# A change to a kernel

A Trainium2 kernel in Tile. Each change is traced through the code before it is run; then its result is given, and at the end why.

## The inputs

From the reference program:

~~~python
D_MODEL = 1024
BATCH = 1
SEQ = 512
DEPTH = 2
N_MIXERS = 3
POOL_WINDOWS = (2, 4, 8, 16)
POOL_GROUPS = len(POOL_WINDOWS)
POOL_GROUP_DIM = D_MODEL // POOL_GROUPS
SGU_CHUNK = 128
SGU_WIDTH = D_MODEL
SGU_HEAD_DIM = 128
SGU_HEADS = SGU_WIDTH // SGU_HEAD_DIM
MLA_HEADS = 16
MLA_Q_LORA = 256
MLA_KV_LORA = 128
MLA_NOPE = 128
MLA_ROPE = 64
MLA_V = 128
ROPE_THETA = 10000.0
Q_BLOCK = 128
D_FF = 4 * D_MODEL
RMS_EPS = 1e-6
LN_EPS = 1e-5
MAX_POS_OFFSET = 4096
N_POOL_LAYERS = len(range(0, DEPTH, N_MIXERS))
N_SGU_LAYERS = len(range(1, DEPTH, N_MIXERS))
N_MLA_LAYERS = len(range(2, DEPTH, N_MIXERS))
kernel_name = 'hybrid_pool_sgu_mla_decoder'
~~~

The reference program's inputs, by name, type and shape:

~~~text
x: float32 [1, 512, 1024]
c: float32 [1, 1024]
positions: int32 [1, 512]
ada_w: float32 [2, 1024, 6144]
ada_b: float32 [2, 6144]
norm_mix_g: float32 [2, 1024]
norm_mlp_g: float32 [2, 1024]
pool_w: float32 [1, 4, 256, 256]
pool_scale: float32 [1, 1024]
sgu_w_in: float32 [1, 1024, 2048]
sgu_ln_g: float32 [1, 1024]
sgu_ln_b: float32 [1, 1024]
sgu_w_s: float32 [1, 8, 128, 128]
sgu_b_s: float32 [1, 8, 128]
sgu_w_out: float32 [1, 1024, 1024]
mla_w_dq_dkv: float32 [0, 1024, 448]
mla_q_norm_g: float32 [0, 256]
mla_kv_norm_g: float32 [0, 128]
mla_w_uq: float32 [0, 256, 3072]
mla_w_ukv: float32 [0, 128, 4096]
mla_w_o: float32 [0, 2048, 1024]
mlp_w1: float32 [2, 1024, 4096]
mlp_w2: float32 [2, 4096, 1024]
final_g: float32 [1024]
~~~

## The kernel

This version passes the check below.

~~~python
from contextlib import ExitStack
import concourse.bass as bass
import concourse.tile as tile
from concourse import mybir
from concourse._compat import with_exitstack
F32 = mybir.dt.float32
F32R = mybir.dt.float32r
AF = mybir.ActivationFunctionType
ALU = mybir.AluOpType
PSUM = bass.MemoryType.PSUM
PE = mybir.EngineType.PE
P = 128
D = 1024
S = 512
KD = D // P
NT = S // P
HEADS = 8
RMS_EPS = 1e-6
LN_EPS = 1e-5
SWEEP = 7
V_C, V_ADAB, V_MIX, V_MLP, V_N = 0, 8, 104, 120, 136
def c_sc(n, k):
    return 24 * n + 2 * k
def c_sh(n, k):
    return 24 * n + 2 * k + 1
def c_g(n, k):
    return 24 * n + 16 + k
@with_exitstack
def decoder_kernel(ctx: ExitStack, tc: tile.TileContext, xtok, vecs, rows, fgrow, ada0, adag, ada1, pool_w, w1s, w1, w2, w_v, w_u, w_o, wsT, lnp, bs, out):
    nc = tc.nc
    V, A, G, T = nc.vector, nc.scalar, nc.gpsimd, nc.tensor
    ctx.enter_context(tc.manual_schedule(engines={PE}))
    cp = ctx.enter_context(tc.tile_pool(name="cp", bufs=1))
    w4 = ctx.enter_context(tc.tile_pool(name="w4", bufs=3))
    wts = ctx.enter_context(tc.tile_pool(name="wts", bufs=5))
    sm = ctx.enter_context(tc.tile_pool(name="sm", bufs=3))
    ps = ctx.enter_context(tc.tile_pool(name="ps", bufs=4, space=PSUM))
    xz = ctx.enter_context(tc.tile_pool(name="xz", bufs=4, space=PSUM))
    ALL = slice(None)
    def f32(t):
        return t.bitcast(F32)
    def bank(name, pool=None):
        pool = pool or ps
        return pool.tile([P, S], F32, name=name, tag="mm" if pool is ps else "xz")
    vec = cp.tile([P, V_N], F32, name="vec")
    nc.sync.dma_start(vec, vecs)
    ones = cp.tile([P, P], F32, name="ones")
    V.memset(ones, 1.0)
    ident = cp.tile([P, P], F32, name="ident")
    G.memset(ident, 0.0)
    G.affine_select(out=ident, in_=ident, compare_op=ALU.not_equal, fill=1.0, base=0, pattern=[[-1, P]], channel_multiplier=1)
    mhalf = cp.tile([P, 4], F32, name="mhalf")
    G.memset(mhalf, -0.5)
    cb = cp.tile([P, D], F32, name="cb")
    mods = [cp.tile([P, 48], F32, name=f"mods{i}") for i in range(2)]
    scl = [[cp.tile([P, KD], F32, name=f"scl{i}{n}") for n in range(2)] for i in range(2)]
    x = cp.tile([P, NT, D], F32, name="x")
    hh = cp.tile([P, KD, S], F32R, name="hh")
    hl = cp.tile([P, KD, S], F32R, name="hl")
    gb = cp.tile([P, D], F32, name="gb")
    def mod(i, c):
        return mods[i][:, c : c + 1]
    def raw4(src):
        r = w4.tile([P, D], F32, name="raw", tag="w4")
        nc.sync.dma_start(r, src)
        return r
    def split(r):
        h = wts.tile([P, D], F32R, name="wh", tag="wh")
        l = wts.tile([P, D], F32R, name="wl", tag="wl")
        A.activation(h, r, AF.Copy)
        V.tensor_tensor(l, r, f32(h), ALU.subtract)
        return h, l
    def cut(hl_, *ix):
        return hl_[0][ix], hl_[1][ix]
    def mm3(o, w, m, first, last, **kw):
        (wh, wl), (mh, ml) = w, m
        T.matmul(o, wl, mh, start=first, stop=False, **kw)
        T.matmul(o, wh, ml, start=False, stop=False, **kw)
        T.matmul(o, wh, mh, start=False, stop=last, **kw)
    def finish_mods(i, b, pm):
        V.tensor_tensor(mods[i][:, 2 * b : 2 * b + 2], pm, vec[:, V_ADAB + 48 * i + 2 * b : V_ADAB + 48 * i + 2 * b + 2], ALU.add)
        n, q = divmod(b, 12)
        if q < 8:
            g0 = (V_MIX, V_MLP)[n] + 8 * i + q
            V.scalar_tensor_tensor(scl[i][n][:, q : q + 1], mod(i, 2 * b), 1.0, vec[:, g0 : g0 + 1], ALU.add, ALU.mult)
    pmv = {}
    def ada_tile(i, t, src, get):
        r = get()
        nc.sync.dma_start(r, src)
        b, j = divmod(t, 2)
        if j == 0:
            pmv[i, b] = sm.tile([P, 2], F32, name="pmv", tag="pmv")
        V.scalar_tensor_tensor(r, r, 1.0, cb, ALU.mult, ALU.mult, accum_out=pmv[i, b][:, j : j + 1])
        if j == 1:
            finish_mods(i, b, pmv.pop((i, b)))
    def get4():
        return w4.tile([P, D], F32, name="ada", tag="w4")
    def spread_cols(cols):
        dg = w4.tile([P, KD, P], F32, name="dg", tag="w4")
        for k in range(KD):
            G.tensor_scalar(dg[:, k], ident, cols[:, k : k + 1], None, ALU.mult)
        for n in range(2):
            po = bank("pb")
            T.matmul(po, ones, dg[:, 4 * n : 4 * n + 4], start=True, stop=True)
            A.activation(gb[:, S * n : S * n + S], po, AF.Copy)
    def rsqrt(src, mul, eps, n):
        v = sm.tile([P, n], F32, name="rv", tag=f"rv{n}")
        V.tensor_scalar(v, src, mul, eps, ALU.mult, ALU.add)
        r = sm.tile([P, n], F32, name="rr", tag=f"rr{n}")
        G.tensor_tensor(r, v, mhalf[:, 0:n], ALU.pow)
        t = sm.tile([P, n], F32, name="rt", tag=f"rt{n}")
        V.scalar_tensor_tensor(t, v, -0.5, r, ALU.mult, ALU.mult)
        V.tensor_tensor(t, t, r, ALU.mult)
        V.scalar_tensor_tensor(r, t, 1.5, r, ALU.add, ALU.mult)
        return r
    with tc.tile_pool(name="st", bufs=1) as st, tc.tile_pool(name="st2", bufs=2) as st2:
        row = st.tile([P, 3 * D], F32, name="row")
        nc.sync.dma_start(row[0:1], rows)
        for t in range(NT):
            nc.sync.dma_start(x[:, t], xtok[t])
        W = P + 16
        edge = st.tile([P, 16], F32, name="edge")
        for t in range(16):
            G.memset(edge[:, t : t + 1], 1.0 / (t + 1))
        band = []
        for g in range(4):
            win = 2 << g
            pm = st.tile([P, 2, W], F32, name=f"band{g}")
            G.memset(pm, 1.0 / win)
            G.tensor_copy(pm[:, 0, : win - 1], edge[:, : win - 1])
            for n in range(2):
                m = pm[:, n]
                G.affine_select(out=m, in_=m, compare_op=ALU.is_ge, fill=0.0, base=0, pattern=[[1, W]], channel_multiplier=-1)
                G.affine_select(out=m, in_=m, compare_op=ALU.is_ge, fill=0.0, base=win - 1, pattern=[[-1, W]], channel_multiplier=1)
                G.tensor_tensor(m[:, 0:P], m[:, 0:P], ident, ALU.subtract)
            band.append(pm)
        ca = st.tile([P, KD], F32, name="ca")
        A.activation(ca, vec[:, V_C : V_C + KD], AF.Silu)
        for n in range(2):
            pc = bank("pc")
            T.matmul(pc, ones[0:1, :], row[0:1, S * n : S * n + S], start=True, stop=True)
            A.activation(cb[:, S * n : S * n + S], pc, AF.Silu)
        cab = st.tile([P, KD, P], F32, name="cab")
        for k in range(KD):
            A.activation(cab[:, k], ones, AF.Copy, scale=ca[:, k : k + 1])
        psb = st.tile([P, D], F32, name="psb")
        for n in range(2):
            pc = bank("pc")
            T.matmul(pc, ones[0:1, :], row[0:1, 2 * D + S * n : 2 * D + S * n + S], start=True, stop=True)
            A.activation(psb[:, S * n : S * n + S], pc, AF.Copy)
        slots = [(w4, "w4")] * 3 + [(wts, "wh"), (wts, "wl")] * 5
        nslot = [0]
        def get_any():
            pool, tag = slots[nslot[0] % len(slots)]
            nslot[0] += 1
            return pool.tile([P, D], F32, name="ada", tag=tag)
        def ada(n, k):
            for j in range(2):
                ada_tile(0, 24 * n + 2 * k + j, ada0[16 * n + 2 * k + j], get_any)
        ss = cp.tile([P, NT], F32, name="ss")
        sq = st.tile([P, D], F32, name="sq")
        for t in range(NT):
            A.activation(sq, x[:, t], AF.Square, accum_out=ss[:, t : t + 1])
        rt = rsqrt(ss, 1.0 / D, RMS_EPS, NT)
        xn = [st.tile([P, D], F32, name=f"xn{t}") for t in range(NT)]
        for t in range(NT):
            A.activation(xn[t], x[:, t], AF.Copy, scale=rt[:, t : t + 1])
        pw = st.tile([P, KD, 256], F32, name="pw")
        b0 = st.tile([P, KD], F32, name="b0")
        xf = st.tile([P, KD, S], F32, name="xf")
        ssg = st.tile([P, NT, 4], F32, name="ssg")
        def window(k):
            po = bank("pq")
            c = slice(P * k, P * k + P)
            for t in range(NT):
                n = P if t == NT - 1 else W
                T.matmul(po[:, P * t : P * t + n], xn[t][:, c], band[k // 2][:, 1 if t else 0, 0:n], start=(t == 0), stop=(t == NT - 1), skip_group_check=True)
            return po
        def gains(g):
            po = bank("pg")
            for j in range(2):
                r = get_any().rearrange("p (k c) -> p k c", k=KD)
                nc.sync.dma_start(r, adag[2 * g + j])
                o = po[:, P * j : P * j + P]
                for k in range(KD):
                    T.matmul(o, cab[:, k], r[:, k], start=(k == 0), stop=False)
                c0 = D + 256 * g + P * j
                T.matmul(o, ones[0:1, :], row[0:1, c0 : c0 + P], start=False, stop=True)
            gp = st2.tile([P, 256], F32, name="gp", tag="gp")
            V.tensor_tensor(gp, po[:, 0:256], psb[:, 256 * g : 256 * g + 256], ALU.mult)
            c = slice(2 * g, 2 * g + 2)
            V.tensor_tensor(pw[:, c], pw[:, c], gp.unsqueeze(1).to_broadcast([P, 2, 256]), ALU.mult)
        def group(g):
            win = 2 << g
            ks = 2 * g, 2 * g + 1
            bg, sh = b0[:, 2 * g : 2 * g + 2], mods[0][:, 4 * g + 1 : 4 * g + 4 : 2]
            V.tensor_scalar(bg, sh, float(win), 1.0 / win, ALU.mult, ALU.mult)
            V.tensor_tensor(bg, bg, sh, ALU.subtract)
            pd = []
            for k in ks:
                p = st2.tile([P, S], F32, name="pd", tag=f"pd{k % 2}")
                A.activation(p, win_of.pop(k), AF.Identity, bias=b0[:, k : k + 1], scale=scl[0][0][:, k : k + 1])
                pd.append(p)
            po = [bank("po", xz) for _ in range(NT)]
            for j in range(2):
                for t in range(NT):
                    T.matmul(po[t][:, 0:256], pd[j][:, P * t : P * t + P], pw[:, 2 * g + j], start=(j == 0), stop=(j == 1))
            c = slice(256 * g, 256 * g + 256)
            for t in range(NT):
                V.tensor_tensor(x[:, t, c], x[:, t, c], po[t][:, 0:256], ALU.add)
                A.activation(sq[:, 0:256], x[:, t, c], AF.Square, accum_out=ssg[:, t, g : g + 1])
        def feature_major(g):
            for k in (2 * g, 2 * g + 1):
                px = bank("px")
                for t in range(NT):
                    T.transpose(px[:, P * t : P * t + P], x[:, t, P * k : P * k + P], ident)
                A.activation(xf[:, k], px, AF.Copy)
        win_of = {}
        for g in range(4):
            ada(0, 2 * g)
            ada(0, 2 * g + 1)
            if g == 0:
                nc.sync.dma_start(pw, pool_w)
            for k in (2 * g, 2 * g + 1):
                win_of[k] = window(k)
            gains(g)
            if g:
                feature_major(g - 1)
            group(g)
        feature_major(3)
        s4 = cp.tile([P, NT], F32, name="s4")
        V.tensor_reduce(s4, ssg, mybir.AxisListType.X, ALU.add)
        r4 = rsqrt(s4, 1.0 / D, RMS_EPS, NT)
        diag = st.tile([P, NT, P], F32, name="diag")
        V.tensor_tensor(diag, ident.unsqueeze(1).to_broadcast([P, NT, P]), r4.unsqueeze(2).to_broadcast([P, NT, P]), ALU.mult)
        rb = bank("rb", xz)
        T.matmul(rb, ones, diag, start=True, stop=True)
        def norm_fm(k):
            t = st2.tile([P, S], F32, name="ht", tag="ht")
            V.scalar_tensor_tensor(t, xf[:, k], scl[0][1][:, k : k + 1], rb, ALU.mult, ALU.mult)
            A.activation(hh[:, k], t, AF.Identity, bias=mod(0, c_sh(1, k)))
            V.scalar_tensor_tensor(hl[:, k], t, mod(0, c_sh(1, k)), f32(hh[:, k]), ALU.add, ALU.subtract)
        def sweep_w(k):
            r = w4.tile([P, D], F32, name="raw", tag="w4")
            nc.sync.dma_start(r[:, 0 : P * SWEEP], w1s[k])
            h = wts.tile([P, D], F32R, name="wh", tag="wh")
            l = wts.tile([P, D], F32R, name="wl", tag="wl")
            c = slice(0, P * SWEEP)
            A.activation(h[:, c], r[:, c], AF.Copy)
            V.tensor_tensor(l[:, c], r[:, c], f32(h)[:, c], ALU.subtract)
            return h, l
        sweep = [bank("po") for _ in range(4)] + [bank("po", xz) for _ in range(SWEEP - 4)]
        for k in range(KD):
            ada(1, k)
            wk = sweep_w(k)
            norm_fm(k)
            for f in range(SWEEP):
                mm3(sweep[f], cut(wk, ALL, slice(P * f, P * f + P)), (hh[:, k], hl[:, k]), k == 0, k == KD - 1)
    def mlp(i, first, extra, last):
        with (
            tc.tile_pool(name="gq", bufs=3) as gq,
            tc.tile_pool(name="su", bufs=1) as su,
            tc.tile_pool(name="op", bufs=2) as op,
            tc.tile_pool(name="w2p", bufs=3) as w2p,
            tc.tile_pool(name="yp", bufs=1) as yp,
        ):
            y = yp.tile([P, NT, D], F32, name="y")
            g = {}
            def put(f, po):
                c, q = divmod(f, 8)
                j, p = divmod(q, 4)
                if p == 0:
                    g[c, j] = gq.tile([P, 4, S], F32, name="g", tag="g")
                t = g[c, j][:, p]
                A.activation(t, po, AF.Relu)
                A.activation(t, t, AF.Square)
            def quad(c, r, j):
                return g[c, j].rearrange("p a (h r t) -> p a h r t", h=2, r=2)[:, :, :, r]
            def f_prep(u):
                c, f = u
                return split(raw4(w1[i, 8 * c + f]))
            def f_run(u, w):
                c, f = u
                po = bank("po")
                wv = w[0].rearrange("p (k c) -> p k c", k=KD), w[1].rearrange("p (k c) -> p k c", k=KD)
                for k in range(KD):
                    mm3(po, cut(wv, ALL, k), (hh[:, k], hl[:, k]), k == 0, k == KD - 1)
                put(8 * c + f, po)
            held = {}
            def b_of(c, r, n):
                t = w2p.tile([P, 4, S], F32, name="b", tag="b")
                nc.sync.dma_start(t, w2[i, c, r, n])
                return t
            def p_prep(u):
                c, m = u
                H = held
                def s_tile(name):
                    return su.tile([P, 4, 2, P], F32, name=name, tag=name)
                if m == 1:
                    wb = H["b11"] = b_of(c, 0, 0)
                    a = quad(c, 0, 0)
                elif m == 5:
                    H["b12"] = b_of(c, 0, 1)
                    wb = H["t"] = H.pop("b11")
                    V.tensor_tensor(wb, H["b12"], wb, ALU.subtract)
                    a = H["s"] = s_tile("s")
                    V.tensor_tensor(a, quad(c, 1, 0), quad(c, 1, 1), ALU.add)
                elif m == 6:
                    H["b22"] = b_of(c, 1, 1)
                    wb = H["t"]
                    V.tensor_tensor(wb, H["b22"], wb, ALU.subtract)
                    a = H["s"]
                    V.tensor_tensor(a, a, quad(c, 0, 0), ALU.subtract)
                    H["u"] = s_tile("u")
                    V.tensor_tensor(H["u"], quad(c, 0, 0), quad(c, 1, 0), ALU.subtract)
                elif m == 3:
                    wb = H["b22"]
                    a = H["s"]
                    V.tensor_tensor(a, quad(c, 0, 1), a, ALU.subtract)
                elif m == 7:
                    wb = H.pop("b12")
                    V.tensor_tensor(wb, H.pop("b22"), wb, ALU.subtract)
                    a = H.pop("u")
                    H.pop("s")
                elif m == 2:
                    wb = H["b21"] = b_of(c, 1, 0)
                    a = quad(c, 0, 1)
                else:
                    wb = H.pop("t")
                    V.tensor_tensor(wb, H.pop("b21"), wb, ALU.subtract)
                    a = quad(c, 1, 1)
                oh = op.tile([P, 4, 2, P], F32R, name="oh", tag="oh")
                ol = op.tile([P, 4, 2, P], F32R, name="ol", tag="ol")
                A.activation(oh, a, AF.Copy)
                V.tensor_tensor(ol, a, f32(oh), ALU.subtract)
                w = [split(wb[:, 2 * q : 2 * q + 2].rearrange("p a b -> p (a b)")) for q in range(2)]
                return (oh, ol), w
            X, Z = {}, {}
            TAKES = {1: (0, 0), 5: (1, 1), 6: (0, 1), 3: (0, 1), 7: (1, 1), 2: (0, 0), 4: (1, 0)}
            LAST = {2: (0, 0), 3: (0, 1), 7: (1, 1), 4: (1, 0)}
            seen = set()
            def p_run(u, ready, halves=(0, 1)):
                c, m = u
                o, w = ready
                banks = X if m in (1, 6, 7, 4) else Z
                first, fin = m in (1, 5, 2), m in (4, 3, 2)
                if first:
                    for hf in halves:
                        banks[hf] = bank("pm", xz)
                for p in range(4):
                    wv = cut(w[p // 2], ALL, slice(S * (p % 2), S * (p % 2) + S))
                    for hf in halves:
                        mm3(banks[hf], cut(o, ALL, p, hf), wv, first and p == 0, fin and p == 3, skip_group_check=True)
                for hf in halves:
                    r, dh = TAKES[m]
                    t = 2 * hf + r
                    yt = y[:, t, S * dh : S * dh + S]
                    if (t, dh) in seen:
                        V.tensor_tensor(yt, yt, banks[hf], ALU.add)
                    else:
                        seen.add((t, dh))
                        A.activation(yt, banks[hf], AF.Copy)
                    if c == 3 and LAST.get(m) == (r, dh):
                        last(t, dh, yt)
            done = first(put)
            units = [("f", (0, f)) for f in range(done, 8)]
            for c in range(4):
                fs = [("f", (c + 1, f)) for f in range(8)] if c < 3 else []
                units += fs[0:2]
                fs = fs[2:]
                for m in (1, 5, 6, 3, 7, 2, 4):
                    units.append(("p", (c, m)))
                    if fs:
                        units.append(fs.pop(0))
            prep = {"f": f_prep, "p": p_prep}
            ready = {}
            extra = list(extra)
            due, at = len(extra) / (len(units) - 6), 0
            for n, (kind, u) in enumerate(units):
                for m in range(n, min(n + 3, len(units))):
                    if m not in ready:
                        ready[m] = prep[units[m][0]](units[m][1])
                while at < len(extra) and at < due * (n + 1):
                    extra[at]()
                    at += 1
                if kind == "f":
                    f_run(u, ready[n])
                elif n < len(units) - 2:
                    p_run(u, ready[n])
                elif n == len(units) - 2:
                    for hf in range(2):
                        for k in (n, n + 1):
                            p_run(units[k][1], ready[k], (hf,))
    sums = {}
    def gated(t, dh, src):
        tmp = sm.tile([P, S], F32, name="tmp", tag="tmp")
        c = slice(S * dh, S * dh + S)
        V.tensor_tensor(tmp, src, gb[:, c], ALU.mult)
        V.tensor_tensor(x[:, t, c], x[:, t, c], tmp, ALU.add)
        if t not in sums:
            sums[t] = sm.tile([P, 2], F32, name="sums", tag=f"sums{t}", bufs=1)
        A.activation(tmp, x[:, t, c], AF.Square, accum_out=sums[t][:, dh : dh + 1])
    def rms(t):
        s = sums.pop(t)
        s1 = sm.tile([P, 1], F32, name="s1", tag="s1")
        V.tensor_tensor(s1, s[:, 0:1], s[:, 1:2], ALU.add)
        return rsqrt(s1, 1.0 / D, RMS_EPS, 1)
    def normed(hf, i, n):
        xs = []
        for r in range(2):
            t = w4.tile([P, D], F32, name="xs", tag="w4")
            A.activation(t, x[:, 2 * hf + r], AF.Copy, scale=rms(2 * hf + r))
            xs.append(t)
        c = slice(256 * hf, 256 * hf + 256)
        for k in range(0, KD, 2):
            px = bank("px")
            for q in range(2):
                for r in range(2):
                    T.transpose(px[:, 256 * q + P * r : 256 * q + P * r + P], xs[r][:, P * (k + q) : P * (k + q) + P], ident)
            tt = sm.tile([P, 2, 256], F32, name="tt", tag="tmp")
            for q in range(2):
                a, b = scl[i][n][:, k + q : k + q + 1], mod(i, c_sh(n, k + q))
                if q:
                    A.activation(tt[:, q], px[:, 256:512], AF.Identity, bias=b, scale=a)
                else:
                    V.tensor_scalar(tt[:, q], px[:, 0:256], a, b, ALU.mult, ALU.add)
            A.activation(hh[:, k : k + 2, c], tt, AF.Copy)
            V.tensor_tensor(hl[:, k : k + 2, c], tt, f32(hh[:, k : k + 2, c]), ALU.subtract)
    def first0(put):
        for f in range(SWEEP):
            put(f, sweep[f])
        return SWEEP
    ex = [lambda q=q: ada_tile(0, 40 + q, ada1[q], get4) for q in range(8)]
    ex += [lambda: spread_cols(mods[0][:, c_g(1, 0) : c_g(1, 0) + KD])]
    ex += [lambda q=q: ada_tile(1, q, ada1[8 + q], get4) for q in range(24)]
    mlp(0, first0, ex, gated)
    tok = [slice(P * t, P * t + P) for t in range(NT)]
    def blocks(src):
        w = [split(raw4(src[q].rearrange("p a b -> p (a b)"))) for q in range(4)]
        return lambda k: cut(w[k // 2], ALL, slice(S * (k % 2), S * (k % 2) + S))
    with (
        tc.tile_pool(name="vp", bufs=1) as vp,
        tc.tile_pool(name="up", bufs=8) as up,
        tc.tile_pool(name="gp", bufs=8) as gp,
    ):
        vt = [vp.tile([P, 2, S], F32, name=f"v{t}") for t in range(NT)]
        lnt = vp.tile([P, 2, D], F32, name="lnt")
        wb = vp.tile([P, 2, HEADS, P], F32, name="wsbs")
        nc.sync.dma_start(lnt, lnp.rearrange("(o a b) -> o a b", o=1, a=2).to_broadcast([P, 2, D]))
        nc.sync.dma_start(wb[:, 0], wsT)
        nc.sync.dma_start(wb[:, 1], bs.rearrange("(o a b) -> o a b", o=1, a=HEADS).to_broadcast([P, HEADS, P]))
        G.affine_select(
            out=wb[:, 0], in_=wb[:, 0], compare_op=ALU.is_ge, fill=0.0, base=0, pattern=[[0, HEADS], [1, P]], channel_multiplier=-1
        )
        for ch in range(2):
            wv = blocks(w_v[ch])
            for hf in range(2):
                if ch == 0:
                    normed(hf, 1, 0)
                ts = (2 * hf, 2 * hf + 1)
                pos = {t: bank("po", xz) for t in ts}
                for k in range(KD):
                    for t in ts:
                        mm3(pos[t], (hh[:, k, tok[t]], hl[:, k, tok[t]]), wv(k), k == 0, k == KD - 1)
                for t in ts:
                    A.activation(vt[t][:, ch], pos[t], AF.Gelu)
        for t in range(NT):
            v = vt[t]
            stt = sm.tile([P, 2, V.BN_STATS_DIM], F32, name="stt", tag="stt")
            for ch in range(2):
                V.bn_stats(stt[:, ch, :], v[:, ch])
            ag = sm.tile([P, V.BN_AGGR_DIM], F32, name="ag", tag="ag")
            V.bn_aggr(ag, stt)
            r = rsqrt(ag[:, 1:2], 1.0, LN_EPS, 1)
            V.tensor_scalar(v, v, ag[:, 0:1], r, ALU.subtract, ALU.mult)
            for n, op in ((0, ALU.mult), (1, ALU.add)):
                V.tensor_tensor(v, v, lnt[:, n].rearrange("p (a b) -> p a b", a=2), op)
        u, gt, wu = {}, {}, {}
        ex = [lambda: spread_cols(mods[1][:, c_g(0, 0) : c_g(0, 0) + KD])]
        ex += [lambda q=q: ada_tile(1, q, ada1[8 + q], get4) for q in range(24, 40)]
        def do_u(n):
            for q in range(n, min(n + 2, KD)):
                if q not in wu:
                    wu[q] = split(raw4(w_u[q]))
            po = bank("po")
            wv = wu[n][0].rearrange("p (k c) -> p k c", k=KD), wu[n][1].rearrange("p (k c) -> p k c", k=KD)
            for k in range(KD):
                mm3(po, cut(wv, ALL, k), (hh[:, k], hl[:, k]), k == 0, k == KD - 1)
            u[n] = up.tile([P, S], F32, name="u", tag="u")
            A.activation(u[n], po, AF.Gelu)
            for _ in range(3):
                if ex:
                    ex.pop(0)()
        def do_mix(hd):
            po = bank("po", xz)
            ch, c0 = hd // 4, P * (hd % 4)
            for t in range(NT):
                T.matmul(po[:, tok[t]], vt[t][:, ch, c0 : c0 + P], wb[:, 0, hd], start=True, stop=True)
            p4 = po.rearrange("p (a b) -> p a b", a=4)
            V.tensor_tensor(p4, p4, wb[:, 1, hd, :].unsqueeze(1).to_broadcast([P, 4, P]), ALU.add)
            V.tensor_tensor(u[hd], po, u[hd], ALU.mult)
            h = gp.tile([P, S], F32R, name="gth", tag="gth")
            l = gp.tile([P, S], F32R, name="gtl", tag="gtl")
            A.activation(h, u[hd], AF.Copy)
            V.tensor_tensor(l, u[hd], f32(h), ALU.subtract)
            gt[hd] = h, l
        for op in "u0 u1 u2 u3 m0 u4 m1 m2 u5 m3 m4 u6 m5 u7 m6 m7".split():
            (do_u if op[0] == "u" else do_mix)(int(op[1]))
        for dh in range(2):
            wo = blocks(w_o[dh])
            for t in range(NT):
                po = bank("po", xz)
                for k in range(KD):
                    mm3(po, cut(gt[k], ALL, tok[t]), wo(k), k == 0, k == KD - 1)
                gated(t, dh, po)
    def first1(put):
        n = 4
        wf = [split(raw4(w1[1, f])) for f in range(n)]
        wf = [(h.rearrange("p (k c) -> p k c", k=KD), l.rearrange("p (k c) -> p k c", k=KD)) for h, l in wf]
        pos = [bank("po", xz) for _ in range(n)]
        for hf in range(2):
            normed(hf, 1, 1)
            c = slice(256 * hf, 256 * hf + 256)
            for k in range(KD):
                for f in range(n):
                    mm3(pos[f][:, c], cut(wf[f], ALL, k), (hh[:, k, c], hl[:, k, c]), k == 0, k == KD - 1)
        for f in range(n):
            put(f, pos[f])
        return n
    fgb = []
    def load_fg():
        fgb.append(w4.tile([P, D], F32, name="fgb", tag="w4"))
        nc.sync.dma_start(fgb[0], fgrow.rearrange("(o a) -> o a", o=1).to_broadcast([P, D]))
    ex = [lambda q=q: ada_tile(1, 40 + q, ada1[48 + q], get4) for q in range(8)]
    ex += [lambda: spread_cols(mods[1][:, c_g(1, 0) : c_g(1, 0) + KD]), load_fg]
    def last1(t, dh, yt):
        gated(t, dh, yt)
        if dh == 0:
            r = rms(t)
            for n in range(2):
                c = slice(S * n, S * n + S)
                V.scalar_tensor_tensor(x[:, t, c], x[:, t, c], r, fgb[0][:, c], ALU.mult, ALU.mult)
                nc.sync.dma_start(out[t, :, n], x[:, t, c])
    mlp(1, first1, ex, last1)
def _ada_columns():
    tiles = []
    for n in range(2):
        sh, sc, g = (8 * (3 * n + m) for m in range(3))
        for k in range(KD):
            tiles += [sc + k, sh + k]
        tiles += [g + k for k in range(KD)]
    return tiles
def _lay_out(inp):
    import numpy as np
    def f(name):
        return np.asarray(inp[name], dtype=np.float32)
    def cols(v):
        return v.reshape(-1, P).T
    def fmajor(w, ct):
        return w.reshape(KD, P, -1, ct).transpose(2, 1, 0, 3).reshape(-1, P, KD * ct)
    def halves(w):
        return w.reshape(4, 2, P, 2, S).transpose(3, 0, 2, 1, 4)
    order = _ada_columns()
    d = {}
    d["xtok"] = f("x")[0].reshape(NT, P, D)
    adab = f("ada_b").reshape(2, 48, P)[:, order]
    d["vecs"] = np.concatenate([cols(v) for v in (f("c"), adab, f("norm_mix_g"), f("norm_mlp_g"))], axis=1)
    d["rows"] = np.concatenate([f("c")[0], adab[0, 16:24].reshape(-1), f("pool_scale")[0]])[None]
    d["fgrow"] = f("final_g")
    aw = f("ada_w").reshape(2, D, 48, P)[:, :, order]
    v0 = aw[0].transpose(1, 2, 0)
    d["ada0"] = np.concatenate([v0[0:16], v0[24:40]])
    d["adag"] = aw[0][:, 16:24].reshape(KD, P, 8, P).transpose(2, 1, 0, 3)
    d["ada1"] = np.concatenate([v0[40:48], aw[1].transpose(1, 2, 0)])
    d["pool_w"] = f("pool_w")[0].reshape(8, P, 256).transpose(1, 0, 2)
    w1 = f("mlp_w1")
    d["w1s"] = w1[0].reshape(KD, P, -1)[:, :, 0 : P * SWEEP]
    d["w1"] = np.stack([fmajor(w, P) for w in w1])
    d["w2"] = f("mlp_w2").reshape(2, 4, 2, 4, P, 2, S).transpose(0, 1, 2, 5, 4, 3, 6)
    win = f("sgu_w_in")[0]
    d["w_v"] = halves(win[:, D:])
    d["w_u"] = fmajor(win[:, :D], P)
    d["w_o"] = halves(f("sgu_w_out")[0])
    d["wsT"] = f("sgu_w_s")[0].transpose(2, 0, 1)
    d["lnp"] = np.concatenate([f("sgu_ln_g")[0], f("sgu_ln_b")[0]])
    d["bs"] = f("sgu_b_s")[0].reshape(-1)
    return {k: np.ascontiguousarray(v) for k, v in d.items()}
def kernel(**inputs):
    import concourse.bacc as _bacc
    from concourse.bass_utils import run_bass_kernel_spmd as _run
    nc = _bacc.Bacc("TRN2", target_bir_lowering=False, num_devices=1)
    arrays, args = {}, []
    for name, a in _lay_out(inputs).items():
        arrays[f"in_{name}"] = a
        args.append(nc.dram_tensor(f"in_{name}", a.shape, mybir.dt.from_np(a.dtype), kind="ExternalInput").ap())
    args.append(nc.dram_tensor("out_0", (4, P, 2, S), F32, kind="ExternalOutput").ap())
    with tile.TileContext(nc) as tc:
        decoder_kernel(tc, *args)
    r = _run(nc, [arrays], core_ids=[0])
    o = r.results[0]["out_0"]
    return o.reshape(1, S, D)
~~~

## The check

Each version is built for the chip and then run in the instruction-level simulator with its race detector on. The run must end, and the outputs must be finite and agree with the reference within bounds. A version can fail by a data race, a semaphore race, a deadlock, NaN or inf, wrong values, a read of memory that it has not written, or a refusal by the build. The simulator fills memory that was never written with NaN and refuses most reads of bytes that still belong to an earlier tile. Tile gives a tile its slot at its first write; tiles of one tag take their slots in the order in which the code first writes them, while other ready work may be reordered; a deadlock over slots is found when the kernel is built.

## Change 1, to the kernel above

~~~diff
--- before.py
+++ after.py
@@ -18,6 +18,8 @@
 RMS_EPS = 1e-6
 LN_EPS = 1e-5
 SWEEP = 7
+LATE = 5
+PAD = 16
 V_C, V_ADAB, V_MIX, V_MLP, V_N = 0, 8, 104, 120, 136
 def c_sc(n, k):
     return 24 * n + 2 * k
@@ -26,7 +28,7 @@
 def c_g(n, k):
     return 24 * n + 16 + k
 @with_exitstack
-def decoder_kernel(ctx: ExitStack, tc: tile.TileContext, xtok, vecs, rows, fgrow, ada0, adag, ada1, pool_w, w1s, w1, w2, w_v, w_u, w_o, wsT, lnp, bs, out):
+def decoder_kernel(ctx: ExitStack, tc: tile.TileContext, xtok, vecs, rows, fgrow, ada0, adag, ada1, pool_w, w1s, w1, w2, w2e, w_v, w_u, w_o, wsT, lnp, bs, out):
     nc = tc.nc
     V, A, G, T = nc.vector, nc.scalar, nc.gpsimd, nc.tensor
     ctx.enter_context(tc.manual_schedule(engines={PE}))
@@ -37,6 +39,7 @@
     ps = ctx.enter_context(tc.tile_pool(name="ps", bufs=4, space=PSUM))
     xz = ctx.enter_context(tc.tile_pool(name="xz", bufs=4, space=PSUM))
     ALL = slice(None)
+    tok = [slice(P * t, P * t + P) for t in range(NT)]
     def f32(t):
         return t.bitcast(F32)
     def bank(name, pool=None):
@@ -64,9 +67,12 @@
         r = w4.tile([P, D], F32, name="raw", tag="w4")
         nc.sync.dma_start(r, src)
         return r
+    def wtile(tag, dt=F32R):
+        return wts.tile([P, D + PAD], dt, name=tag, tag=tag)[:, 0:D]
+    def wpair():
+        return wtile("wh"), wtile("wl")
     def split(r):
-        h = wts.tile([P, D], F32R, name="wh", tag="wh")
-        l = wts.tile([P, D], F32R, name="wl", tag="wl")
+        h, l = wpair()
         A.activation(h, r, AF.Copy)
         V.tensor_tensor(l, r, f32(h), ALU.subtract)
         return h, l
@@ -153,7 +159,7 @@
         def get_any():
             pool, tag = slots[nslot[0] % len(slots)]
             nslot[0] += 1
-            return pool.tile([P, D], F32, name="ada", tag=tag)
+            return pool.tile([P, D], F32, name="ada", tag=tag) if pool is w4 else wtile(tag, F32)
         def ada(n, k):
             for j in range(2):
                 ada_tile(0, 24 * n + 2 * k + j, ada0[16 * n + 2 * k + j], get_any)
@@ -177,7 +183,7 @@
                 T.matmul(po[:, P * t : P * t + n], xn[t][:, c], band[k // 2][:, 1 if t else 0, 0:n], start=(t == 0), stop=(t == NT - 1), skip_group_check=True)
             return po
         def gains(g):
-            po = bank("pg")
+            po = bank("pg", xz)
             for j in range(2):
                 r = get_any().rearrange("p (k c) -> p k c", k=KD)
                 nc.sync.dma_start(r, adag[2 * g + j])
@@ -190,44 +196,44 @@
             V.tensor_tensor(gp, po[:, 0:256], psb[:, 256 * g : 256 * g + 256], ALU.mult)
             c = slice(2 * g, 2 * g + 2)
             V.tensor_tensor(pw[:, c], pw[:, c], gp.unsqueeze(1).to_broadcast([P, 2, 256]), ALU.mult)
-        def group(g):
+        pds = {}
+        def pooled(g):
             win = 2 << g
-            ks = 2 * g, 2 * g + 1
             bg, sh = b0[:, 2 * g : 2 * g + 2], mods[0][:, 4 * g + 1 : 4 * g + 4 : 2]
             V.tensor_scalar(bg, sh, float(win), 1.0 / win, ALU.mult, ALU.mult)
             V.tensor_tensor(bg, bg, sh, ALU.subtract)
-            pd = []
-            for k in ks:
-                p = st2.tile([P, S], F32, name="pd", tag=f"pd{k % 2}")
-                A.activation(p, win_of.pop(k), AF.Identity, bias=b0[:, k : k + 1], scale=scl[0][0][:, k : k + 1])
-                pd.append(p)
-            po = [bank("po", xz) for _ in range(NT)]
-            for j in range(2):
-                for t in range(NT):
-                    T.matmul(po[t][:, 0:256], pd[j][:, P * t : P * t + P], pw[:, 2 * g + j], start=(j == 0), stop=(j == 1))
+            for k in (2 * g, 2 * g + 1):
+                pds[k] = st2.tile([P, S], F32, name="pd", tag=f"pd{k % 2}")
+                A.activation(pds[k], window(k), AF.Identity, bias=b0[:, k : k + 1], scale=scl[0][0][:, k : k + 1])
+        def group(g):
             c = slice(256 * g, 256 * g + 256)
-            for t in range(NT):
-                V.tensor_tensor(x[:, t, c], x[:, t, c], po[t][:, 0:256], ALU.add)
-                A.activation(sq[:, 0:256], x[:, t, c], AF.Square, accum_out=ssg[:, t, g : g + 1])
+            for h in range(2):
+                po = bank("po", xz).rearrange("p (t c) -> p t c", t=2)
+                for q in range(2):
+                    t = 2 * h + q
+                    for j in range(2):
+                        T.matmul(po[:, q], pds[2 * g + j][:, P * t : P * t + P], pw[:, 2 * g + j], start=(j == 0), stop=(j == 1))
+                V.tensor_tensor(x[:, 2 * h : 2 * h + 2, c], x[:, 2 * h : 2 * h + 2, c], po, ALU.add)
+                for t in (2 * h, 2 * h + 1):
+                    A.activation(sq[:, 0:256], x[:, t, c], AF.Square, accum_out=ssg[:, t, g : g + 1])
         def feature_major(g):
             for k in (2 * g, 2 * g + 1):
                 px = bank("px")
                 for t in range(NT):
                     T.transpose(px[:, P * t : P * t + P], x[:, t, P * k : P * k + P], ident)
                 A.activation(xf[:, k], px, AF.Copy)
-        win_of = {}
-        for g in range(4):
-            ada(0, 2 * g)
-            ada(0, 2 * g + 1)
-            if g == 0:
-                nc.sync.dma_start(pw, pool_w)
-            for k in (2 * g, 2 * g + 1):
-                win_of[k] = window(k)
-            gains(g)
-            if g:
-                feature_major(g - 1)
-            group(g)
-        feature_major(3)
+        for g in range(6):
+            if g < 4:
+                ada(0, 2 * g)
+                ada(0, 2 * g + 1)
+                if g == 0:
+                    nc.sync.dma_start(pw, pool_w)
+                pooled(g)
+                gains(g)
+            if 1 <= g < 5:
+                group(g - 1)
+            if g >= 2:
+                feature_major(g - 2)
         s4 = cp.tile([P, NT], F32, name="s4")
         V.tensor_reduce(s4, ssg, mybir.AxisListType.X, ALU.add)
         r4 = rsqrt(s4, 1.0 / D, RMS_EPS, NT)
@@ -243,8 +249,7 @@
         def sweep_w(k):
             r = w4.tile([P, D], F32, name="raw", tag="w4")
             nc.sync.dma_start(r[:, 0 : P * SWEEP], w1s[k])
-            h = wts.tile([P, D], F32R, name="wh", tag="wh")
-            l = wts.tile([P, D], F32R, name="wl", tag="wl")
+            h, l = wpair()
             c = slice(0, P * SWEEP)
             A.activation(h[:, c], r[:, c], AF.Copy)
             V.tensor_tensor(l[:, c], r[:, c], f32(h)[:, c], ALU.subtract)
@@ -256,7 +261,7 @@
             norm_fm(k)
             for f in range(SWEEP):
                 mm3(sweep[f], cut(wk, ALL, slice(P * f, P * f + P)), (hh[:, k], hl[:, k]), k == 0, k == KD - 1)
-    def mlp(i, first, extra, last):
+    def mlp(i, first, extra, last, ending):
         with (
             tc.tile_pool(name="gq", bufs=3) as gq,
             tc.tile_pool(name="su", bufs=1) as su,
@@ -339,7 +344,8 @@
             TAKES = {1: (0, 0), 5: (1, 1), 6: (0, 1), 3: (0, 1), 7: (1, 1), 2: (0, 0), 4: (1, 0)}
             LAST = {2: (0, 0), 3: (0, 1), 7: (1, 1), 4: (1, 0)}
             seen = set()
-            def p_run(u, ready, halves=(0, 1)):
+            def p_run(u, ready):
+                halves = (0, 1)
                 c, m = u
                 o, w = ready
                 banks = X if m in (1, 6, 7, 4) else Z
@@ -360,22 +366,53 @@
                     else:
                         seen.add((t, dh))
                         A.activation(yt, banks[hf], AF.Copy)
-                    if c == 3 and LAST.get(m) == (r, dh):
-                        last(t, dh, yt)
+                    if c == 2 and LAST.get(m) == (r, dh):
+                        V.tensor_tensor(yt, yt, gb[:, S * dh : S * dh + S], ALU.mult)
+                        V.tensor_tensor(x[:, t, S * dh : S * dh + S], x[:, t, S * dh : S * dh + S], yt, ALU.add)
+            wq = {}
+            def q_prep(u):
+                dh, t = u
+                if t == 0:
+                    wq[dh] = [split(raw4(w2e[i, dh, q].rearrange("p a b -> p (a b)"))) for q in range(4)]
+                if dh:
+                    return kept[t]
+                if t < 2:
+                    oh = op.tile([P, KD, P], F32R, name="qh", tag="oh")
+                    ol = op.tile([P, KD, P], F32R, name="ql", tag="ol")
+                else:
+                    o = w2p.tile([P, 2, KD, P], F32R, name="qo", tag="b")
+                    oh, ol = o[:, 0], o[:, 1]
+                for j in range(2):
+                    a, k = g[3, j][:, :, tok[t]], slice(4 * j, 4 * j + 4)
+                    A.activation(oh[:, k], a, AF.Copy)
+                    V.tensor_tensor(ol[:, k], a, f32(oh[:, k]), ALU.subtract)
+                kept[t] = oh, ol
+                return kept[t]
+            kept = {}
+            def q_run(u, o):
+                dh, t = u
+                po = bank("pm", xz)
+                for k in range(KD):
+                    mm3(po, cut(o, ALL, k), cut(wq[dh][k // 2], ALL, slice(S * (k % 2), S * (k % 2) + S)), k == 0, k == KD - 1)
+                last(t, dh, po)
+                if dh and t == 2:
+                    ending()
             done = first(put)
             units = [("f", (0, f)) for f in range(done, 8)]
-            for c in range(4):
-                fs = [("f", (c + 1, f)) for f in range(8)] if c < 3 else []
-                units += fs[0:2]
-                fs = fs[2:]
+            for c in range(3):
+                fs = [("f", (c + 1, f)) for f in range(8)]
+                units += fs[0:3]
+                fs = fs[3:]
                 for m in (1, 5, 6, 3, 7, 2, 4):
                     units.append(("p", (c, m)))
                     if fs:
                         units.append(fs.pop(0))
-            prep = {"f": f_prep, "p": p_prep}
+            units += [("q", (dh, t)) for dh in range(2) for t in range(NT)]
+            prep = {"f": f_prep, "p": p_prep, "q": q_prep}
+            run = {"f": f_run, "p": p_run, "q": q_run}
             ready = {}
             extra = list(extra)
-            due, at = len(extra) / (len(units) - 6), 0
+            due, at = max(0.4, len(extra) / (len(units) - 6)), 0
             for n, (kind, u) in enumerate(units):
                 for m in range(n, min(n + 3, len(units))):
                     if m not in ready:
@@ -383,14 +420,7 @@
                 while at < len(extra) and at < due * (n + 1):
                     extra[at]()
                     at += 1
-                if kind == "f":
-                    f_run(u, ready[n])
-                elif n < len(units) - 2:
-                    p_run(u, ready[n])
-                elif n == len(units) - 2:
-                    for hf in range(2):
-                        for k in (n, n + 1):
-                            p_run(units[k][1], ready[k], (hf,))
+                run[kind](u, ready[n])
     sums = {}
     def gated(t, dh, src):
         tmp = sm.tile([P, S], F32, name="tmp", tag="tmp")
@@ -433,8 +463,7 @@
     ex = [lambda q=q: ada_tile(0, 40 + q, ada1[q], get4) for q in range(8)]
     ex += [lambda: spread_cols(mods[0][:, c_g(1, 0) : c_g(1, 0) + KD])]
     ex += [lambda q=q: ada_tile(1, q, ada1[8 + q], get4) for q in range(24)]
-    mlp(0, first0, ex, gated)
-    tok = [slice(P * t, P * t + P) for t in range(NT)]
+    mlp(0, first0, ex, gated, lambda: normed(0, 1, 0))
     def blocks(src):
         w = [split(raw4(src[q].rearrange("p a b -> p (a b)"))) for q in range(4)]
         return lambda k: cut(w[k // 2], ALL, slice(S * (k % 2), S * (k % 2) + S))
@@ -455,13 +484,13 @@
         for ch in range(2):
             wv = blocks(w_v[ch])
             for hf in range(2):
-                if ch == 0:
-                    normed(hf, 1, 0)
                 ts = (2 * hf, 2 * hf + 1)
                 pos = {t: bank("po", xz) for t in ts}
                 for k in range(KD):
                     for t in ts:
                         mm3(pos[t], (hh[:, k, tok[t]], hl[:, k, tok[t]]), wv(k), k == 0, k == KD - 1)
+                    if k == LATE and (ch, hf) == (0, 0):
+                        normed(1, 1, 0)
                 for t in ts:
                     A.activation(vt[t][:, ch], pos[t], AF.Gelu)
         for t in range(NT):
@@ -513,17 +542,20 @@
                 for k in range(KD):
                     mm3(po, cut(gt[k], ALL, tok[t]), wo(k), k == 0, k == KD - 1)
                 gated(t, dh, po)
+                if dh == 1 and t == 2:
+                    normed(0, 1, 1)
     def first1(put):
         n = 4
         wf = [split(raw4(w1[1, f])) for f in range(n)]
         wf = [(h.rearrange("p (k c) -> p k c", k=KD), l.rearrange("p (k c) -> p k c", k=KD)) for h, l in wf]
         pos = [bank("po", xz) for _ in range(n)]
         for hf in range(2):
-            normed(hf, 1, 1)
             c = slice(256 * hf, 256 * hf + 256)
             for k in range(KD):
                 for f in range(n):
                     mm3(pos[f][:, c], cut(wf[f], ALL, k), (hh[:, k, c], hl[:, k, c]), k == 0, k == KD - 1)
+                if k == LATE and hf == 0:
+                    normed(1, 1, 1)
         for f in range(n):
             put(f, pos[f])
         return n
@@ -535,13 +567,13 @@
     ex += [lambda: spread_cols(mods[1][:, c_g(1, 0) : c_g(1, 0) + KD]), load_fg]
     def last1(t, dh, yt):
         gated(t, dh, yt)
-        if dh == 0:
+        if dh == 1:
             r = rms(t)
             for n in range(2):
                 c = slice(S * n, S * n + S)
                 V.scalar_tensor_tensor(x[:, t, c], x[:, t, c], r, fgb[0][:, c], ALU.mult, ALU.mult)
                 nc.sync.dma_start(out[t, :, n], x[:, t, c])
-    mlp(1, first1, ex, last1)
+    mlp(1, first1, ex, last1, lambda: None)
 def _ada_columns():
     tiles = []
     for n in range(2):
@@ -576,7 +608,9 @@
     w1 = f("mlp_w1")
     d["w1s"] = w1[0].reshape(KD, P, -1)[:, :, 0 : P * SWEEP]
     d["w1"] = np.stack([fmajor(w, P) for w in w1])
-    d["w2"] = f("mlp_w2").reshape(2, 4, 2, 4, P, 2, S).transpose(0, 1, 2, 5, 4, 3, 6)
+    w2 = f("mlp_w2").reshape(2, 4, 2, 4, P, 2, S)
+    d["w2"] = w2[:, 0:3].transpose(0, 1, 2, 5, 4, 3, 6)
+    d["w2e"] = np.stack([halves(w[3 * D :]) for w in f("mlp_w2")])
     win = f("sgu_w_in")[0]
     d["w_v"] = halves(win[:, D:])
     d["w_u"] = fmajor(win[:, :D], P)
~~~

### Trace

1. The diff, hunk by hunk.
 - Constants `LATE`, `PAD`; new argument `w2e`; `tok` moved up.
 - `wtile` allocates `[P, D + PAD]` and returns `[:, 0:D]`; `wpair`, `split`, `get_any` and `sweep_w` use it (tags `wh`, `wl`, 5 buffers).
 - `gains` takes its bank from `xz`. `pooled(g)` runs windows and fills `pds`. `group` uses two `xz` banks, each holding two 256-column halves. The loop runs to 6 with lags.
 - `mlp`: chunks 0 to 2 stay on the seven-product scheme, chunk 3 becomes plain `q` units; `c == 2` folds `y` into `x`; the tail is replaced.
 - `normed` calls move: `ending`, `LATE`, `t == 2`.
 - `last1` triggers on `dh == 1`. Host: `w2` keeps three chunks, `w2e` is new.

2. SBUF growth. The pads add 16·4·10 = 640 bytes per partition. Is the total near the limit?
 - cp: vec 544, ones 512, ident 512, mhalf 16, cb 4096, mods 384, scl 128, x 16384, hh 16384, hl 16384, gb 4096, ss and s4 32; about 59472.
 - w4 12288. wts 10·4160 = 41600.
 - sm: pmv 24; rv, rr, rt for n=4 144 and n=1 36; tmp 6144; sums 32; s1 12; stt about 144; ag about 24. With padding, "SBUF padded to 32×128B" reads as 32 bytes per partition, so about 7.2 KB.
 - Base about 120.6 KB.
 - mlp pools: gq 3·8192 = 24576; su s and u 2·4096 = 8192; op 2 tags·2·4096 = 16384; w2p 3·8192 = 24576; y 16384; sum 90112.
 - Total about 210.7 thousand bytes against about 208 KiB.

3. That is close, so it is added in bytes.
 - cp with 32-byte rounding: 544+512+512+32+4096+(192·2)+(32·4)+16384·3+4096+32+32 = 59520.
 - sm: pmv 3·32=96; rv4, rr4, rt4 288; rv1, rr1, rt1 288; tmp 6144; sums0..3 4·32=128; s1 96; stt 2·6·4=48→64·3=192; ag 96; sum 7328.
 - 59520+12288+41600+7328 = 120736. Plus 90112 = 210848. Free: about 2,000.
 - SGU scope: vp 16384+8192+8192 = 32768; up 16384; gp 32768; total 81920, smaller.
 - st scope: row 12288, edge 64, band 4·1152=4608, ca 32, cab 4096, psb 4096, sq 4096, xn 16384, pw 8192, b0 32, xf 16384, ssg 64, diag 2048 = 72384; st2: gp 2048, pd0 and pd1 8192, ht 4096 = 14336; total 86720, smaller.
 - The new tiles in `op` and `w2p`: qh 8·128·4 = 4096, the tag's size; qo 2·8·128·4 = 8192, the tag's size. No growth. It fits.

4. Shapes of `wtile`. A slice of a tile `[:, 0:D]` with row 1040. `.rearrange("p (k c) -> p k c")` splits a contiguous dim: fine. `f32(h)` bitcasts an AP with row pitch 1040 between equal-size dtypes. `f32(hh[:, k])` already bitcasts slices. `accum` in `ada_tile` is F32 in, F32 out. One tag mixes F32R and F32 tiles, as before.

5. Pool phase.
 - `pooled(g)` reads `scl[0][0]` columns 2g, 2g+1, written by `finish_mods` for b=4g and 4g+2 from `ada(0,2g)` and `ada(0,2g+1)`. `mods[0][:, 4g+1:4g+4:2]` is b=2k sc at column 2k, sh at 2k+1: `ada` tile 24n+2k is even t for... here `ada_tile` t = 2k+j, and b = t//2 = k, holding mods columns 2k, 2k+1. So b=2g, 2g+1 gives columns 4g..4g+3. Written.
 - `finish_mods` with q = b uses `mod(i, 2*b)` and fills `scl` column k. Good.
 - The window is a PE write to ps, then an ACT evacuation emitted immediately.
 - `pds` tags pd0, pd1 with 2 buffers. At g=2, `pooled(2)` takes the slots of g=0, whose readers are in `group(0)`, emitted at g=1 before. At g=1 `pooled(1)` uses slot 2, and `group(0)` follows. Closed.
 - PE order g=1: window(2), window(3), gains(1), group(0). window(1's) ps banks: released by ACT. ACT needs `b0`, `scl` from V, from DMA. No PE loop.

6. `gains` reads `pw` columns and multiplies in place before `group(g)`, which now comes one round later. `gp` has 2 buffers. xz use: pg 1, then po 2 per round of 4. Readers are V only. Closed.

7. `group` bank: `po[:, q]` is columns 256q..256q+255 of one bank. For q=0: j=0 start, j=1 stop; then q=1 start clears the bank's written bits, while q=0 is already finished and its data stays. The group is complete, so correct. `po` `[P,2,256]` has the shape of `x[:, 2h:2h+2, c]`. Within `group`, the PE writes both halves before V reads; the bank is tracked. `ssg` `[:, t, g]` is written for all g by g=4. `feature_major(g-2)` at g=2..5 covers 0..3, each after `group(g-2)` at g-1. Good.
 Does `window` read `xn`, independent of updated `x`? `xn` is a copy made before. Closed.

8. Sweep banks: 4 ps and 3 xz, and `rb` takes the fourth xz. Released by `put` in `first0`. As emitted, `put(0..6)` is on ACT, with no later PE need before it. `g[0,0]`, `g[0,1]` use 2 gq slots of 3.

9. Unit order and gq slots, 3 buffers. Units: f(0,7); c=0: f(1,0), f(1,1), f(1,2), p1, f(1,3), p5, f(1,4), p6, ...
 - `g[1,0]` is written by f(1,0): third slot. `g[1,1]` first written by f(1,4), which reuses the slot of `g[0,0]`. Readers of `g[0,0]`: p_prep m=1, 5, 6 (s and u). Prep runs two units ahead: at unit p5, m=6 prep is emitted (p5, f, p6). f(1,4) sits between p5 and p6, so p6 prep is emitted at p5, before f(1,4) runs. Good.
 - Then `g[2,0]` takes `g[0,1]`'s slot: at f(2,0), after c=0's seventh product. Readers m=5, 3, 2, 4. f's in c=0: after p1 3, p5 4, p6 5, p3 6, p7 7, then p2, p4. All prepped by f(2,0). Before, fs[0:2] ended one unit later; still good.
 - c=2: fs are (3,f): `g[3,0]` takes `g[1,1]`'s slot, `g[3,1]` takes `g[2,0]`'s, by the same count. Chunk mapping: g[0,0]A, g[0,1]B, g[1,0]C, g[1,1]A, g[2,0]B, g[2,1]C, g[3,0]A, g[3,1]B. `g[2,1]` in C needs `g[1,0]`'s readers done by p6 of c=1. Same pattern. Closed.

10. ACT in-order hazard: `put` for f(1,4) waits on A's readers. The readers are V ops (s, u, and ol for m=1) and ACT copy oh for m=1, all emitted earlier. `s` tag bufs 1: m=5's `s` for c+1 needs c's m=3 copies. Prepped in order.

11. `q_prep` slots. q units follow p4 of c=2. At unit p2 (index n), the preps of p4 and q(0,0) are emitted; actual order: ..., p7, f? With fs[3:] five: p1 f p5 f p6 f p3 f p7 f p2 p4. At p2, q(0,0) is prepped: `wq[0]` = 4 splits, 4 of each `wh`/`wl`. wts 5 buffers: p4 holds 2 and p2 holds 2. The order is p2's 2, p4's 2, wq[0]'s 4: total 8 > 5. Allocations at p2's turn are made before `p_run(p2)` is emitted. Splits 1 fits the fifth buffer; splits 2, 3 need p2's slots, released by p2's matmuls; split 4 needs p4's first slot. PE order is p2, p4, q(0,0). Nothing of p2's or p4's run waits on the splits except by an in-order engine. ACT and V are scheduled by priority, not manually; only PE is manual. Could the ACT stream block? The split activation waits for p2's matmuls; p2's operands (oh, ol, w) were emitted earlier. p4's oh, ol: prepped before q(0,0). p2's bank is xz; X banks held by 6,7,4 open (2), Z (2) of 5,6?,3: `banks` for 5,3,2 is Z. p2 is `first`, allocating new xz after 3's fin. Evacuated by ACT or V adds emitted earlier (m=3). Closed.
 But is release tied to program order? The release depends on accessors; p2's matmuls are traced after the splits. Tile gives slots at first write in traced order; a release whose accessors are traced later still works only if PE can be scheduled ahead. Old code did likewise: u+2 preps with 3 ready units of 2 slots each = 6 > 5. So lookahead beyond the slots was already needed, and PE proceeds on its own order.

12. Does another w4 or op resource close a cycle? q(0,0)'s `raw4` ×4 in w4 (3 buffers): each raw is freed after its split. Raw 4 waits for raw 1's split, which needs only buffer 5. Raw for splits 2, 3, 4 may hold all three w4 slots while waiting on p2's and p4's matmuls. Those matmuls need no w4: p4's weights were split from `wb`, not raw. `oh` for q(0,0): tag `oh` 2 buffers, held by p2 and p4; needs p2's matmuls. Fine.
 At p4's turn q(0,1) prep: oh needs p4's matmuls. At q(0,0): q(0,2) prep takes w2p `b`. The b tiles: c=2's live are t (b11's tile), b21; `b` 3 buffers, all readers done by p4's prep. Two of three. Good.
 At q(0,2): q(1,0) prep emits `wq[1]`: 4 more splits, with wq[0] holding 4 of 5. Split 1 fits in the fifth; splits 2..4 wait for wq[0][0..2], whose last readers are q(0,3). q(0,3) needs its operands, prepped already. `last(t, dh)` for q(0,2), q(0,3) uses `gb` and `tmp`. w4 is blocked by raws 2..4 until q(0,3) matmuls finish. Does anything before q(0,3) on PE need w4? `extra`: must be finished.

13. Extras count. mlp 0: 33 extras; units: 1 + 3·(3+7+5)=45 → 46, +8 = 54. due = max(0.4, 33/48=0.6875). All done at n+1 = 48 (index 47; q(0,1) at index 47, since q(0,0)=46). But the fold at c==2 reads `gb`: spread_cols is extra 9 (index 8), emitted near n=12, and c=2 ends at n≈45. Written. The later ada extras emit w4 allocations after wq[0]'s raws: extras near n=46, 47 wait for raw release; no PE dependence. Fine.
 mlp 1: done=4, units 4+45+8=57, extras 10, due 0.4: all emitted by n=24. `fgb` is extra 10, held in w4 to the end; w4 then has 2 slots. Was this so before? Yes, the old due was 10/(units−6), late. Now `load_fg` comes at n≈24 of 57: w4 effective depth 2 through all later raws. Raws free after splits; progress needs one slot. Fine. `spread_cols` for gb at n≈21: `gb` last read by SGU `gated`, traced earlier. Closed.
 `mods[1][c_g(1,0)..]`: c_g = 24+16 = 40..47; the extra fills them before. Good.

14. `ending`: in q_run (1,2), `normed(0,1,0)` is emitted after `last(2,1)`, before q(1,3). `normed(0)` reads x t=0,1 and rms(0), rms(1): sums have both columns, since dh 0 and 1 have run for t=0,1. `sums[t]` bufs=1 popped; re-created later by tag. It writes `hh` columns 0..255; the last readers of old hh are mlp 0's f_run, all finished in trace. It allocates 2 w4 `xs`; wq[1]'s raws earlier. PE: transposes before q(1,3) need ps bank and xs; xs need w4, which need wq[1] raw release, which need q(0,3). Fine. mods/scl[1][0] : ada_tile(1, 0..23) cover b 0..11 → columns 0..23, scl q 0..7 columns. Emitted by n=47; before. 
 `normed` in mlp 0 `sums` for hf=0 popped; hf=1 at LATE: t=2,3 done.

15. LATE: in the w_v loop at k==5, `normed(1,1,0)` is in the middle of an accumulation of pos on xz; transposes go to ps banks. w_v `blocks` used 4 splits via w4, released. `hh` half 1 is written while half 0 is read: disjoint. In `first1` the pos[f] first pass covers c=0:256, the second pass has k==0 start on 256:512 of the same bank: the first half is complete (k==7). Same for old code. At SGU, `normed(0,1,1)` after (dh1,t2): `hh` is overwritten; the readers do_u are traced earlier. `sums` 0,1 complete. scl[1][1] columns: `ex` q 24..39: 16 entries plus spread = 17; do_u pops 3 ×8 = 24 ≥ 17. Good.
 Then `first1`'s w4 raws come after xs. Fine. `wf` 4 splits.

16. Correctness of the fold at c==2. LAST: (0,0) at m=2, (0,1) at 3, (1,1) at 7, (1,0) at 4. `yt·gb` is added to `x`; later q gated adds chunk 3. All eight (t, dh) covered. Is yt still modified after? For r=0,dh=1: TAKES m=6 then 3, last 3. Fine: same table as before with c=3.
 X bank running sums: 1→6→7→4; fin at 4. 

17. `a = g[3, j][:, :, tok[t]]`: [P,4,128], matching `oh[:, k]`. `tok` is the outer one. Feature index: g[3,j] position p is feature block 24+4j+p, `w2e` halves(w[3D:]) reshape (4,2,P,2,S) → (dh, q, P, 2, S): block 2q+b. k//2, k%2 match. `u` order (dh,t) ok. The `w2e[i, dh, q]` has shape (P,2,S). Stack gives [2,2,4,P,2,S].
 `kept` defined after `q_prep`, before calls. For t<2 at dh=1 `kept` retains oh (2 buffers) with no later oh allocation. Good. `w2` token `d` order: w2e after w2 in dict, and in the signature after w2. Matches.
 Token indexing: earlier quad splits tokens (h r t): t=2h+r; tok[t] agrees.

18. Is the pool close a problem? `ending`'s `normed` uses only outer pools. `wq[1]` readers end within. `last1` at dh==1: rms(t), then x is scaled and stored; both dh halves already added. sums dh=0 was written. `sums[t]` single buffer. Good.

19. q_run banks: xz 4; previous X/Z banks evacuated by V adds. `gated(t,dh,po)` reads PSUM `src` in `tensor_tensor` with gb in SBUF: one PSUM input, legal. In `group`, likewise. `q_prep` at t≥2 writes F32R in a tile tagged `b` of F32: 4-byte.

20. Forecast. The riskiest access is the eight-split prefetch in `q_prep` against five `wh`/`wl` slots; it closes because PE's p2, p4 and q(0,3) need nothing behind those splits. The SBUF sum leaves about 2 KB free. No fault was found, so a pass is expected, with residual doubt over slots and space.

Verdict before the run: it passes the check (chance of passing: 77 in 100).

### Result

The version passed the check. It also gave the right result on a Trainium2 chip.

## Why change 1 passed

A near version read memory that it had not written, or went out of bounds:

~~~text
RuntimeError: Attempt to read data for sbuf tensor g_2526 (id: 390) accessed memory that's potentially conflicting with
  - g_1640 (line 278, id: 259)
~~~

From that version to this one:

~~~diff
--- before.py
+++ after.py
@@ -402,6 +402,6 @@
             for c in range(3):
                 fs = [("f", (c + 1, f)) for f in range(8)]
-                units += fs[0:2]
-                fs = fs[2:]
+                units += fs[0:3]
+                fs = fs[3:]
                 for m in (1, 5, 6, 3, 7, 2, 4):
                     units.append(("p", (c, m)))
~~~

The easiest place to break is the first chunk-3 prep. `q_prep` reads `a = g[3, j][:, :, tok[t]]`, all four blocks of `g[3, 1]`. The last block is written by `put` in the `f_run` of unit (3, 7). Preps run up to two units ahead through `range(n, min(n + 3, len(units)))`, before the current unit runs.

With `units += fs[0:3]`, chunk 2 ends f(3,7), p2, p4, q(0,0). The prep of q(0,0) is emitted at p2, after `f_run` of (3, 7). Every block is written first.

With `fs[0:2]` the end is p2, f(3,7), p4, q(0,0). The prep of q(0,0) falls at f(3,7), ahead of its `f_run`, so block 3 of `g[3, 1]` is read before its write.

The message fits: one `g` tile is read where an earlier `g` tile's bytes still lie. Likely `g_2526` is `g[3, 1]` and `g_1640` is `g[2, 0]`, which held the same one of three `gq` slots. The message does not give the indices.

The rule comes from the code's emission order and from the message: Tile orders a read only after writes already issued in the code.

The trace in hindsight. The forecast was right, but no step decided this risk. Step 11 listed the order "p7 f p2 p4" and placed the prep of q(0,0) at p2, yet asked only about slots, never whether f(3,7) was written. Step 9 likewise checked only slot reuse.

False words:
- Step 5: "b=4g and 4g+2"; the values are 2g and 2g+1, as its own later line has it.
- Step 13: "All done at n+1 = 48"; 32 < 0.6875·47 = 32.31, so the last extra is emitted at n+1 = 47, index 46, which is q(0,0).
- Step 11: "At unit p2 (index n), the preps of p4 and q(0,0) are emitted"; p4's prep is emitted one unit earlier, at f(3,7), and only that of q(0,0) falls at p2.
- Step 20: "eight-split prefetch in `q_prep`" is loose; `q_prep` makes four splits at a time, once per `dh`. The eight of step 11 are four of these and the four that p2 and p4 hold.

The pass settles the doubts over slots and space.

To carry over. When a software-pipelined unit list is reordered or gains a new kind of unit, find the index at which each lookahead prep is emitted. Check that every block it reads was written by a unit that ran at an earlier index, apart from checking slots.
